# Hybrid gated-linear and softmax attention layer with routed mixture of experts

A Trainium2 kernel in raw Bass, and a series of changes to it. Each change is traced through the code, then its result is given.

The sync engine streams weights through six `raw` slots; the scalar engine rounds each unit to `hi`, the vector engine forms the remainder `lo`, and the tensor engine multiplies both, with `hi_ready`, `lo_ready` and `units_used` counting the units. After the attention heads and the output projection, the vector engine routes tokens, writes `nrounds` and raises `routed`. The expert loop runs `n_rounds` times over `E` experts with up to 64 token rows each, using `pick` to gather rows and `bank[0]` to `bank[5]` for results. Scattering lags one expert behind: pass `n` scatters the rows of expert `n - 1`, and the first pass uses row number `BIG`, which the bounds check drops. The counts `idx_ready`, `y_ready`, `scattered` and `idn_ready` order `idx`, `yrow` and `idn` between the pool and vector engines.

## The inputs

The reference program's inputs, by name, type and shape:

~~~text
x: float32 [1, 256, 2048]
meta_tokens: float32 [16, 2048]
norm1_g: float32 [1, 2048]
w_in: float32 [1, 2048, 6168]
b_fox_f: float32 [1, 8]
gla_w_gate2: float32 [1, 16, 512]
gla_b_gate: float32 [1, 512]
gla_norm_g: float32 [1, 256]
fox_norm_g: float32 [1, 128]
w_out: float32 [1, 2048, 2048]
norm2_g: float32 [1, 2048]
w_router_group: float32 [1, 2048, 4]
b_router_group: float32 [1, 4]
w_router_expert: float32 [1, 4, 2048, 8]
b_router_expert: float32 [1, 4, 8]
w_exp_gate: float32 [1, 4, 8, 2048, 512]
w_exp_up: float32 [1, 4, 8, 2048, 512]
w_exp_down: float32 [1, 4, 8, 512, 2048]
norm_f_g: float32 [2048]
~~~

## The kernel

This version passes the check below. Parts that the changes do not touch are left out, as marked.

~~~python
from contextlib import ExitStack
import concourse.bass as bass
from concourse import mybir
F32 = mybir.dt.float32
F32R = mybir.dt.float32r
U32 = mybir.dt.uint32
ALU = mybir.AluOpType
ACT = mybir.ActivationFunctionType
AX = mybir.AxisListType.X
P = 128
EPS = 1e-6
GLA_TAU = 16.0
CHUNK = 64
SLOTS = 64
RAW = 6
SPLIT = 2
UNIT = 2048
BIG = 4096.0
LOWEST = -3.4028234663852886e38
def hybrid_layer(nc, x, meta_tokens, norm1_g, w_in, b_fox_f, gla_w_gate2, gla_b_gate, gla_norm_g,
                 fox_norm_g, w_out, norm2_g, w_router_group, b_router_group, w_router_expert,
                 b_router_expert, w_exp_gate, w_exp_up, w_exp_down, norm_f_g, out):
    _, SEQ, D = x.shape
    META = meta_tokens.shape[0]
    L = META + SEQ
    KD = D // P
    TT = SEQ // P
    GH = gla_w_gate2.shape[2] // P
    DV = gla_norm_g.shape[1]
    VH = DV // P
    FH = b_fox_f.shape[1]
    HD = fox_norm_g.shape[1]
    G, E8 = w_router_expert.shape[1], w_router_expert.shape[3]
    E = G * E8
    FE = w_exp_gate.shape[4]
    RANK = gla_w_gate2.shape[1]
    NCH = SEQ // CHUNK
    QSCALE = float(P) ** -0.5
    FOX_COLS = 3 * FH * HD
    GLA_COL0 = FOX_COLS + FH
    GLA_BLOCKS = GH + GH + GH * VH + GH * VH
    Z_COL = GLA_COL0 + GLA_BLOCKS * P
    NB = GLA_BLOCKS + FOX_COLS // P
    GQ, GK, GV, GR = 0, GH, 2 * GH, 2 * GH + GH * VH
    FQ = GLA_BLOCKS
    FK, FV = FQ + FH, FQ + 2 * FH
    Z_AT = 32
    U_IN = 1
    U_OUT = U_IN + NB
    NOUT = (D // 512) * (D // 512)
    U_EXP = U_OUT + NOUT
    PER = 12
# ... lines 53 to 59 left out
    with ExitStack() as ctx:
        def sem(name):
            return ctx.enter_context(nc.semaphore(name))
        class Area:
            def __init__(self, at):
                self.at = at
            def __call__(self, name, shape, dt=F32):
                size = 4
                for n in shape[1:]:
                    size *= n
                t = nc.alloc_sbuf_tensor_at(name, shape, dt, offset=self.at)
                self.at += (size + 31) // 32 * 32
                assert self.at <= SBUF_END, name
                return t
        SBUF_END = nc.sbuf_top
# ... lines 75 to 78 left out
        resid = keep("resid", [P, TT, D])
        ident = keep("ident", [P, P])
        above = keep("above", [P, P])
        chunkm = keep("chunkm", [P, P])
# ... lines 83 to 119 left out
        st = head("st", [P, NCH, DV])
        qs = [head(f"qs{i}", [P, SEQ]) for i in range(2)]
        pr = head("pr", [P, TT, L])
        pt = head("pt", [P, 3, P])
        ptm = head("ptm", [META, TT, P])
        vf = [head(f"vf{i}", [P, 1 + TT, HD]) for i in range(2)]
        junk = head("junk", [P, DV])
        zt = head("zt", [RANK, L])
        lowest = head("lowest", [P, P])
        reset = head("reset", [P, L])
        mix_area = Area(temp.at)
        mixh = mix_area("mixh", [P, KD, SEQ], F32R)
        mixl = mix_area("mixl", [P, KD, SEQ], F32R)
        ex = Area(keep.at)
        g2b = ex("g2b", [P, D])
        u2 = ex("u2", [P, TT, D])
        key = ex("key", [P, TT, E + 1])
        rowid = ex("rowid", [P, TT, E + 1])
        pick = ex("pick", [P, TT, SLOTS], F32R)
        idn = ex("idn", [SLOTS, 1], U32)
        idx = ex("idx", [SLOTS, 1], U32)
        nil = ex("nil", [SLOTS, 1], U32)
        empty = ex("empty", [P, 1])
        cw = ex("cw", [P, TT, 2])
        rounds = ex("rounds", [P, 4])
        limit = ex("limit", [P, 4])
        nrounds = ex("nrounds", [P, 1], U32)
        rt = {}
        for name, n in (("lg", G + E), ("gp", 8), ("gm", 8), ("gi", 8), ("ge", 8), ("oh", G), ("sel8", 8),
                        ("pe", 8), ("top", 8), ("ti", 8), ("eid", 2), ("m0", E), ("m1", E), ("mm", E), ("t32", E)):
            rt[name] = ex("rt_" + name, [P, TT, n])
        gix = ex("gix", [P, TT, 8], U32)
        tix = ex("tix", [P, TT, 8], U32)
        esum = ex("esum", [P, 32])
        u2_area = Area(ex.at)
        u2h = u2_area("u2h", [P, TT, D], F32R)
        u2l = u2_area("u2l", [P, TT, D], F32R)
        ex2 = Area(u2_area.at)
        yrow = ex2("yrow", [SLOTS, D])
        ylo = ex2("ylo", [SLOTS, D])
        xs = ex2("xs", [P, KD, 2 * SLOTS], F32R)
        hs = ex2("hs", [P, FE // P, 2 * SLOTS], F32R)
        glo = ex2("glo", [SLOTS, FE])
        gsum = ex2("gsum", [SLOTS, FE])
        ulo = ex2("ulo", [SLOTS, FE])
        usum = ex2("usum", [SLOTS, FE])
        u2t = Area(u2_area.at)("u2t", [P, KD, SEQ])
        fin = Area(ex.at)
        yk = fin("yk", [P, TT, 2, D])
        gfb = Area(keep.at)("gfb", [P, D])
        scratch = nc.dram_tensor("expert_rows", [2 * SEQ, D], F32)
        bank = [ctx.enter_context(nc.psum_tensor(f"bank{i}", [P, 512], F32)) for i in range(8)]
        masks_ready = sem("masks_ready")
        heads_consts = sem("heads_consts")
        params_in = sem("params_in")
# ... lines 175 to 235 left out
        route_d = sem("route_d")
        route_a = sem("route_a")
        ranks = sem("ranks")
        routed = sem("routed")
        pick_ready = sem("pick_ready")
        xs_mm = sem("xs_mm")
        xs_ready = sem("xs_ready")
        glo_ready = sem("glo_ready")
        gsum_ready = sem("gsum_ready")
        silu_e = sem("silu_e")
        ulo_ready = sem("ulo_ready")
        usum_ready = sem("usum_ready")
        h_ready = sem("h_ready")
        h_t = sem("h_t")
        hsh_ready = sem("hsh_ready")
        hsl_ready = sem("hsl_ready")
        idn_ready = sem("idn_ready")
        idx_ready = sem("idx_ready")
        ylo_ready = sem("ylo_ready")
        y_ready = sem("y_ready")
        scattered = sem("scattered")
        scatters = sem("scatters")
        yk_in = sem("yk_in")
        out_ready = sem("out_ready")
        stat_zero = sem("stat_zero")
        summed = sem("summed")
        idn_mm = sem("idn_mm")
        stand_in = sem("stand_in")
        key_moved = sem("key_moved")
        stored = sem("stored")
        def slot(c):
            return c % RAW
        def turn(c, m):
            return m + c // RAW
        def nth(c, m):
            return RAW * m + c
        def hi_unit(act, c, m=0):
            act.wait_ge(raw_in[slot(c)], 16 * (turn(c, m) + 1))
            if c == 0:
                act.wait_ge(narrow_in, 16)
            if c >= SPLIT:
                act.wait_ge(units_used, nth(c - SPLIT + 1, m))
            act.copy(hi[c % SPLIT][:, :], raw[slot(c)][:, :]).then_inc(hi_ready, 1)
        def lo_unit(dve, c, m=0):
            dve.wait_ge(hi_ready, nth(c + 1, m))
            if c >= SPLIT:
                dve.wait_ge(units_used, nth(c - SPLIT + 1, m))
            dve.tensor_tensor(lo[c % SPLIT][:, :], raw[slot(c)][:, :], hi[c % SPLIT][:, :].bitcast(F32),
                              ALU.subtract).then_inc(lo_ready, 1)
        def load_unit(sp, source, c, m=0):
            if c >= RAW:
                sp.wait_ge(lo_ready, nth(c - RAW + 1, m))
            n = source.shape[-1]
            sp.dma_start(raw[slot(c)][:, :].rearrange("p (k n) -> p k n", n=n),
                         source).then_inc(raw_in[slot(c)], 16)
        STRAIGHT = U_IN + RAW
        LOOPS = (NB - RAW) // RAW
        def part(w, k, n):
            return w[:, k * n:(k + 1) * n]
        def chunked(t):
            return t.rearrange("p h (c i) -> p h c i", i=CHUNK)
# ... lines 297 to 299 left out
        def _(sp):
            sp.dma_start(resid[:, :, :], x[0].rearrange("(t p) d -> p t d", p=P)).then_inc(x_in, 16)
            sp.dma_start(mn[:, :], meta_tokens).then_inc(x_in, 16)
            sp.dma_start(g1[:, :], norm1_g[0].rearrange("(p k) -> p k", k=KD)).then_inc(x_in, 16)
            sp.wait_ge(raw_zero, 1)
            narrow = raw[0][:, :].rearrange("p (k n) -> p k n", n=P)
            sp.dma_start(narrow[:, :, 0:FH], win[:, :, FOX_COLS:FOX_COLS + FH]).then_inc(raw_in[0], 16)
            sp.dma_start(narrow[:, :, Z_AT:Z_AT + RANK],
                         win[:, :, Z_COL:Z_COL + RANK]).then_inc(narrow_in, 16)
            for c in range(U_IN, STRAIGHT):
                load_unit(sp, win[:, :, GLA_COL0 + (c - U_IN) * P:GLA_COL0 + (c - U_IN + 1) * P], c)
            with sp.Fori(0, (GLA_BLOCKS - RAW) // RAW) as i:
                for j in range(RAW):
                    c = STRAIGHT + j
                    col = GLA_COL0 + (c - U_IN) * P + RAW * P * i
                    load_unit(sp, win[:, :, bass.ds(col, P)], c, i)
            with sp.Fori(0, (NB - GLA_BLOCKS) // RAW) as i:
                for j in range(RAW):
                    c = U_IN + GLA_BLOCKS + j
                    load_unit(sp, win[:, :, bass.ds(j * P + RAW * P * i, P)], c, i)
            for n in range(D // 512):
                for q in range(D // 512):
                    load_unit(sp, wout[q * 512:(q + 1) * 512, n * 512:(n + 1) * 512]
                              .rearrange("(k p) n -> p k n", p=P), U_OUT + n * (D // 512) + q)
            def expert(e, m):
                for w, first in ((wg, 0), (wu, 4)):
                    for q in range(4):
                        load_unit(sp, w[e, q * 512:(q + 1) * 512, :].rearrange("(k p) n -> p k n", p=P),
                                  U_EXP + first + q, m)
                for q in range(4):
                    load_unit(sp, wd[e, q * P:(q + 1) * P, :].rearrange("(k p) n -> p k n", p=P),
                              U_EXP + 8 + q, m)
            with sp.Fori(0, E) as e:
                expert(e, 2 * e)
            sp.wait_ge(routed, 1)
            n_rounds = sp.value_load(nrounds[0:1, 0:1], min_val=1, max_val=SEQ // SLOTS)
            with sp.If(n_rounds > 1):
                with sp.Fori(1, n_rounds) as r:
                    with sp.Fori(0, E) as e:
                        expert(e, 2 * E * r + 2 * e)
            sp.wait_ge(scattered, 16 * E * n_rounds + 16)
            rows = scratch[:, :].rearrange("(k t p) d -> p t k d", k=2, p=P)
            for t in range(TT):
                for k in range(2):
                    sp.dma_start(yk[:, t, k, :], rows[:, t, k, :]).then_inc(yk_in, 16)
            out_rows = out[0].rearrange("(t p) d -> p t d", p=P)
            for t in range(TT):
                sp.wait_ge(out_ready, t + 1)
                sp.dma_start(out_rows[:, t, :], u2[:, t, :]).then_inc(stored, 16)
            sp.wait_ge(stored, 16 * TT)
        @block.gpsimd
        def _(pool):
            pool.memset(ones[:, :], 1.0).then_inc(masks_ready, 1)
            pool.wait_ge(masks_ready, 1)
            pool.affine_select(out=ident[:, :], in_=ones[:, 0:P], pattern=[[1, P]], compare_op=ALU.is_equal,
                               fill=0.0, base=0, channel_multiplier=-1).then_inc(masks_ready, 1)
            pool.affine_select(out=above[:, :], in_=ones[:, 0:P], pattern=[[1, P]], compare_op=ALU.is_gt,
                               fill=0.0, base=0, channel_multiplier=-1).then_inc(masks_ready, 1)
            pool.affine_select(out=chunkm[:, :], in_=ones[:, 0:P], pattern=[[1, P]], compare_op=ALU.is_ge,
                               fill=0.0, base=0, channel_multiplier=-1).then_inc(masks_ready, 1)
            pool.wait_ge(masks_ready, 4)
            pool.memset(chunkm[0:CHUNK, CHUNK:P], 0.0).then_inc(masks_ready, 1)
            pool.iota(count[:, :], [[1, CHUNK + 1]], base=0, channel_multiplier=0,
                      allow_small_or_imprecise_dtypes=True).then_inc(masks_ready, 1)
            pool.iota(rowno[:, :], [[0, 1]], base=0, channel_multiplier=1,
                      allow_small_or_imprecise_dtypes=True).then_inc(masks_ready, 1)
            for dst, src in ((gbias[:, :], gla_b_gate[0].rearrange("(h p) -> p h", p=P)),
                             (ggain[:, :], gla_norm_g[0].rearrange("(h p) -> p h", p=P)),
                             (fgain[:, :], fox_norm_g[0].rearrange("(p a) -> p a", a=1)),
                             (wgate2[:, :], gla_w_gate2[0]),
                             (fbias[:, :], b_fox_f[0].rearrange("(p a) -> p a", a=1))):
                pool.dma_start(dst, src, allow_slow_non_contiguous=True).then_inc(params_in, 16)
            pool.dma_start(wr[:, :, 0:G], w_router_group[0].rearrange("(p k) n -> p k n", k=KD)).then_inc(routers_in, 16)
            for g in range(G):
                pool.dma_start(wr[:, :, G + g * E8:G + (g + 1) * E8],
                               w_router_expert[0, g].rearrange("(p k) n -> p k n", k=KD)).then_inc(routers_in, 16)
            pool.dma_start(br[:, 0:G], b_router_group[0:1, :].broadcast_to([P, G])).then_inc(routers_in, 16)
            pool.dma_start(br[:, G:G + E], b_router_expert[0].rearrange("(a g) e -> a (g e)", a=1)
                           .broadcast_to([P, E])).then_inc(routers_in, 16)
            pool.wait_ge(units_used, U_OUT)
            pool.memset(sel[:, :, :], 1.0).then_inc(heads_consts, 1)
            pool.memset(reset[:, :], 1.0).then_inc(heads_consts, 1)
            pool.memset(a2[0][:, :, :], 0.0).then_inc(heads_consts, 1)
            pool.memset(a2[1][:, :, :], 0.0).then_inc(heads_consts, 1)
            pool.wait_ge(heads_consts, 4)
            pool.affine_select(out=sel[:, :, :], in_=sel[:, :, :], pattern=[[1, FH], [0, P]],
                               compare_op=ALU.is_equal, fill=0.0, base=0,
                               channel_multiplier=-1).then_inc(heads_consts, 1)
            pool.memset(reset[:, 0:1], 0.0).then_inc(heads_consts, 1)
            for n in range(NCH):
                pool.memset(reset[:, META + n * CHUNK:META + n * CHUNK + 1], 0.0).then_inc(heads_consts, 1)
            pool.wait_ge(mixl_ready, KD)
            pool.dma_start(g2b[:, :], norm2_g[0:1, :].broadcast_to([P, D])).then_inc(routers_in, 16)
            pool.memset(rt["gp"][:, :, :], LOWEST).then_inc(masks_ready, 1)
            pool.memset(key[:, :, E:E + 1], 0.0).then_inc(masks_ready, 1)
            pool.memset(rowid[:, :, E:E + 1], 0.0).then_inc(masks_ready, 1)
            pool.memset(nil[:, :], 0).then_inc(masks_ready, 1)
            for i in range(4):
                pool.memset(limit[:, i:i + 1], float(SLOTS * i)).then_inc(masks_ready, 1)
            pool.wait_ge(u2_ready, TT)
            pool.dma_start(gfb[:, :], norm_f_g.rearrange("(a d) -> a d", a=1).broadcast_to([P, D])).then_inc(routers_in, 16)
            pool.wait_ge(routed, 1)
            pool.tensor_copy(idx[:, :], empty[0:SLOTS, :]).then_inc(idx_ready, 1)
            n_rounds = pool.value_load(nrounds[0:1, 0:1], min_val=1, max_val=SEQ // SLOTS)
            def scatter():
                pool.indirect_dma_start(scratch[:, :], bass.IndirectOffsetOnAxis(ap=idx[:, 0:1], axis=0),
                                        yrow[:, :], None, bounds_check=2 * SEQ - 1,
                                        oob_is_err=False).then_inc(scattered, 16)
            with pool.Fori(0, n_rounds) as r:
                with pool.Fori(0, E) as e:
                    n = E * r + e
                    pool.wait_ge(y_ready, 4 * n + 4)
                    pool.wait_ge(idx_ready, n + 1)
                    pool.sem_inc(scatters, 1)
                    scatter()
                    pool.wait_ge(scattered, 16 * n + 16)
                    pool.wait_ge(idn_ready, n + 1)
                    pool.tensor_tensor(idx[:, :], idn[:, :], nil[:, :], ALU.add).then_inc(idx_ready, 1)
            pool.wait_ge(y_ready, 4 * E * n_rounds + 4)
            pool.wait_ge(idx_ready, E * n_rounds + 1)
            pool.sem_inc(scatters, 1)
            scatter()
        @block.scalar
        def _(act):
            steps = [0]
            def own(ins):
                steps[0] += 1
                ins.then_inc(act_step, 1)
                act.wait_ge(act_step, steps[0])
            def root(n, src, dst):
                act.wait_ge(root_in, n)
                act.activation(dst, src, ACT.Sqrt).then_inc(root_out, 1)
            act.wait_ge(x_in, 48)
            act.wait_ge(stat_zero, 1)
            for t in range(TT):
                own(act.activation(xjunk[:, :], resid[:, t, :], ACT.Square, accum_out=stat[:, t:t + 1]))
            act.activation(xjunk[0:META, :], mn[:, :], ACT.Square, accum_out=stat[0:META, TT:TT + 1]).then_inc(sums_ready, 1)
            root(1, stat2[:, 0:TT + 1], stat[:, 0:TT + 1])
            hi_unit(act, 0)
            for k in range(KD):
                act.wait_ge(xt_ready, k + 1)
                act.activation(uh[:, k, :], bank[k % 4][:, 0:L], ACT.Copy,
                               scale=g1[:, k:k + 1]).then_inc(uh_ready, 1)
            hi_unit(act, 1)
            def proj_copy(c, m=0):
                act.wait_ge(units_used, nth(c + 1, m))
                act.copy(proj[:, c - U_IN + RAW * m, :] if isinstance(m, int) else
                         proj[:, bass.ds(c - U_IN + RAW * m, 1), :].rearrange("p a l -> p (a l)"),
                         bank[c % 2][:, 0:L]).then_inc(proj_out, 1)
# ... lines 449 to 475 left out
            def gla_v(h):
                act.wait_ge(kv_t, h + 1)
                if h:
                    act.wait_ge(o_g, h)
                own(act.copy(vn[0:META, 0, :], bank[2][0:META, 0:DV]))
                own(act.copy(vn[:, 1, :], bank[2][:, DV:2 * DV]))
                act.copy(vn[:, 2, :], bank[3][:, 0:DV]).then_inc(v_ready, 1)
# ... lines 483 to 498 left out
            def fox_exp(h):
                act.wait_ge(bias_f, h + 1)
                if h:
                    act.wait_ge(p_t, h)
                for t in range(TT):
                    w = META + (t + 1) * P
                    ins = act.activation(pr[:, t, 0:w], bank[2 + t][:, 0:w], ACT.Exp, bias=rs[:, h, 4 + t:5 + t],
                                         accum_out=rs[:, h, 6 + t:7 + t])
                ins.then_inc(p_ready, 1)
            def fox_v(h):
                act.wait_ge(vf_t, h + 1)
                if h >= 2:
                    act.wait_ge(o_f, h - 1)
                own(act.copy(vf[h % 2][0:META, 0, :], bank[6][0:META, 0:HD]))
                act.copy(vf[h % 2][:, 1:3, :].rearrange("p a b -> p (a b)"), bank[6][:, HD:3 * HD]).then_inc(vf_ready, 1)
            def fox_pt(h):
                act.wait_ge(p_t, h + 1)
                if h:
                    act.wait_ge(o_f, h)
                act.copy(pt[:, :, :].rearrange("p a b -> p (a b)"), bank[4][:, 0:3 * P]).then_inc(pt_a, 1)
# ... lines 519 to 572 left out
            def gathered(q, before):
                act.wait_ge(xs_mm, before + q + 1)
                act.copy(xs[:, 4 * q:4 * q + 4, :].rearrange("p k s -> p (k s)"),
                         bank[6 + q % 2][:, :]).then_inc(xs_ready, 1)
            def result_lo(n):
                act.wait_ge(units_used, nth(U_EXP, 2 * n))
                for q in range(4):
                    act.copy(ylo[:, 512 * q:512 * (q + 1)], bank[2 + q][SLOTS:P, :]).then_inc(ylo_ready, 1)
            act.wait_ge(routed, 1)
            act.wait_ge(stand_in, 1)
            n_rounds = act.value_load(nrounds[0:1, 0:1], min_val=1, max_val=SEQ // SLOTS)
            with act.Fori(0, n_rounds) as r:
                for q in range(4):
                    gathered(q, 4 * (E + 1) * r)
                with act.Fori(0, E) as e:
                    n = E * r + e
                    for j in range(PER):
# ... lines 590 to 601 left out
                        if j == 7:
                            act.wait_ge(gsum_ready, n + 1)
                            act.activation(glo[:, :], gsum[:, :], ACT.Silu).then_inc(silu_e, 1)
                        if j == 9:
                            act.wait_ge(h_t, n + 1)
# ... lines 607 to 616 left out
        def _(dve):
            steps = [0]
            def own(ins):
                steps[0] += 1
                ins.then_inc(dve_step, 1)
                dve.wait_ge(dve_step, steps[0])
            def mean_eps(dst, src, n):
                dve.tensor_scalar(dst, src, 1.0 / n, EPS, ALU.mult, ALU.add).then_inc(root_in, 1)
            dve.memset(stat[:, :], 0.0).then_inc(stat_zero, 1)
            dve.memset(raw[0][:, :], 0.0).then_inc(raw_zero, 1)
# ... lines 627 to 716 left out
            def gla_k(h):
                dve.wait_ge(kv_t, h + 1)
                if h:
                    dve.wait_ge(upd_g, h)
                own(dve.tensor_copy(kln[0:META, 0, :], bank[1][0:META, 0:P]))
                dve.tensor_copy(kln[:, 1:3, :].rearrange("p a b -> p (a b)"), bank[1][:, P:3 * P]).then_inc(k_ready, 1)
            def gla_states(h):
                dve.wait_ge(upd_g, h + 1)
                if h:
                    dve.wait_ge(o_g, h)
                own(dve.tensor_copy(st[:, 0, :], upd[0]))
                for n in range(1, NCH):
                    ins = dve.scalar_tensor_tensor(
                        out=st[:, n, :], in0=st[:, n - 1, :], scalar=dec[:, h, n - 1:n],
                        in1=upd[n], op0=ALU.mult, op1=ALU.add)
                    if n < NCH - 1:
                        own(ins)
                ins.then_inc(st_ready, 1)
# ... lines 735 to 738 left out
            def fox_q(h):
                if h >= 2:
                    dve.wait_ge(scores_f, h - 1)
                dve.tensor_scalar(qs[h % 2][:, :], proj[:, FQ + h, META:L], QSCALE, None, ALU.mult).then_inc(q_ready, 1)
            def fox_mask(h):
                dve.wait_ge(scores_f, h + 1)
                for t in range(TT):
                    own(dve.copy_predicated(bank[2 + t][:, META + t * P:META + (t + 1) * P],
                                            above[:, :].bitcast(U32), lowest[:, :]))
                    own(dve.tensor_reduce(rs[:, h, t:t + 1], bank[2 + t][:, 0:META + (t + 1) * P], AX, ALU.max))
                own(dve.tensor_tensor(rs[:, h, 2:4], rs[:, h, 0:2], cq[:, :, h], ALU.add))
                dve.tensor_tensor(rs[:, h, 4:6], cq[:, :, h], rs[:, h, 2:4], ALU.subtract).then_inc(bias_f, 1)
            def fox_pt_meta(h):
                dve.wait_ge(p_t, h + 1)
                if h:
                    dve.wait_ge(o_f, h)
                dve.tensor_copy(ptm[:, :, :].rearrange("p a b -> p (a b)"), bank[5][0:META, 0:TT * P]).then_inc(pt_d, 1)
# ... lines 756 to 778 left out
            dve.wait_ge(sq_f, FH)
            own(dve.tensor_scalar(ss[:, 0:TT * GH], ss[:, 0:TT * GH], 1.0 / DV, EPS, ALU.mult, ALU.add))
            mean_eps(ss[:, TT * GH:], ss[:, TT * GH:], HD)
            dve.wait_ge(root_out, 2)
# ... lines 783 to 811 left out
            def residual(n):
                dve.wait_ge(units_used, U_OUT + (D // 512) * (n + 1))
                for t in range(TT):
                    r = resid[:, t, 512 * n:512 * (n + 1)]
                    ins = dve.tensor_tensor(r, bank[2 * (n % 2) + t][:, :], r, ALU.add)
                    if t < TT - 1:
                        ins.then_inc(dve_step, 1)
                        steps[0] += 1
                ins.then_inc(resid_ready, 1)
            for c in range(U_OUT + 2, U_EXP):
                lo_unit(dve, c)
                if (c - U_OUT) % 4 == 1 and c - U_OUT > 4:
                    residual((c - U_OUT) // 4 - 1)
            residual(D // 512 - 1)
            dve.wait_ge(sums_ready, 2)
            mean_eps(stat2[:, 0:TT], stat[:, 0:TT], D)
            dve.wait_ge(root_out, 3)
            own(dve.reciprocal(stat2[:, 0:TT], stat[:, 0:TT]))
            dve.wait_ge(routers_in, 16 * (G + 4))
            for t in range(TT):
                dve.scalar_tensor_tensor(out=u2[:, t, :], in0=resid[:, t, :], scalar=stat2[:, t:t + 1],
                                         in1=g2b[:, :], op0=ALU.mult, op1=ALU.mult).then_inc(u2_ready, 1)
            for t in range(TT):
                dve.wait_ge(u2h_ready, t + 1)
                dve.wait_ge(u2_ready, t + 1)
                dve.tensor_tensor(u2l[:, t, :], u2[:, t, :], u2h[:, t, :].bitcast(F32),
                                  ALU.subtract).then_inc(u2l_ready, 1)
            dve.wait_ge(logits, 1)
            dve.wait_ge(masks_ready, 15)
            lg = rt["lg"]
            own(dve.tensor_tensor(lg[:, :, :], bank[5][:, 0:TT * 64].rearrange("p (t n) -> p t n", t=TT)[:, :, 0:G + E],
                                  br[:, None, :].broadcast_to([P, TT, G + E]), ALU.add))
            own(dve.tensor_copy(rt["gp"][:, :, 0:G], lg[:, :, 0:G]))
            for t in range(TT):
                own(dve.max(rt["gm"][:, t, :], rt["gp"][:, t, :]))
                own(dve.max_index(gix[:, t, :], rt["gm"][:, t, :], rt["gp"][:, t, :]))
            dve.tensor_scalar(esum[:, 0:TT], rt["gm"][:, :, 0], -1.0, None, ALU.mult).then_inc(route_d, 1)
            own(dve.tensor_copy(rt["gi"][:, :, :], gix[:, :, :]))
            for t in range(TT):
                own(dve.tensor_scalar(rt["oh"][:, t, :], count[:, 0:G], rt["gi"][:, t, 0:1], None, ALU.is_equal))
            own(dve.tensor_tensor(rt["t32"][:, :, :].rearrange("p t (g e) -> p t g e", g=G),
                                  lg[:, :, G:].rearrange("p t (g e) -> p t g e", g=G),
                                  rt["oh"][:, :, :, None].broadcast_to([P, TT, G, E8]), ALU.mult))
            own(dve.tensor_reduce(rt["sel8"][:, :, :], rt["t32"][:, :, :].rearrange("p t (g e) -> p t e g", g=G),
                                  AX, ALU.add))
            own(dve.tensor_reduce(esum[:, 8:10], rt["sel8"][:, :, :], AX, ALU.max))
            dve.tensor_scalar(esum[:, 4:6], esum[:, 8:10], -1.0, None, ALU.mult).then_inc(route_d, 1)
            dve.wait_ge(route_a, 2)
            own(dve.reciprocal(esum[:, 10:12], esum[:, 2:4]))
            own(dve.reciprocal(esum[:, 12:14], esum[:, 6:8]))
# ... lines 862 to 866 left out
            own(dve.tensor_copy(rt["ti"][:, :, :], tix[:, :, :]))
            own(dve.tensor_tensor(esum[:, 14:16], rt["top"][:, :, 0], rt["top"][:, :, 1], ALU.add))
            own(dve.reciprocal(esum[:, 16:18], esum[:, 14:16]))
            own(dve.tensor_tensor(cw[:, :, :], rt["top"][:, :, 0:2],
# ... lines 871 to 873 left out
            for t in range(TT):
                own(dve.scalar_tensor_tensor(out=rt["eid"][:, t, :], in0=rt["gi"][:, t, 0:1].broadcast_to([P, 2]),
                                             scalar=float(E8), in1=rt["ti"][:, t, 0:2], op0=ALU.mult, op1=ALU.add))
                for k in range(2):
                    own(dve.tensor_scalar(rt[f"m{k}"][:, t, :], count[:, 0:E], rt["eid"][:, t, k:k + 1], None,
                                          ALU.is_equal))
            dve.tensor_tensor(rt["mm"][:, :, :], rt["m0"][:, :, :], rt["m1"][:, :, :], ALU.add).then_inc(route_d, 1)
            for t in range(TT):
                for k in range(2):
                    own(dve.tensor_scalar(esum[:, 20 + 2 * t + k:21 + 2 * t + k], rowno[:, :],
                                          float(k * SEQ + t * P) - BIG, None, ALU.add))
                own(dve.tensor_scalar(rt["t32"][:, t, :], rt["m1"][:, t, :], esum[:, 21 + 2 * t:22 + 2 * t], None, ALU.mult))
                own(dve.scalar_tensor_tensor(out=rowid[:, t, 0:E], in0=rt["m0"][:, t, :],
                                             scalar=esum[:, 20 + 2 * t:21 + 2 * t], in1=rt["t32"][:, t, :],
                                             op0=ALU.mult, op1=ALU.add))
            own(dve.memset(empty[:, :], BIG))
            dve.wait_ge(ranks, 1)
            dve.wait_ge(route_d, 3)
            for t in range(TT):
                own(dve.scalar_tensor_tensor(out=key[:, t, 0:E], in0=bank[6][:, 64 * t:64 * t + E], scalar=1.0,
                                             in1=rt["mm"][:, t, :], op0=ALU.add, op1=ALU.mult))
            own(dve.tensor_reduce(esum[:, 18:19], bank[6][:, 2 * 64:2 * 64 + E], AX, ALU.max))
            own(dve.tensor_scalar(rounds[:, :], limit[:, :], esum[:, 18:19], None, ALU.is_lt))
            own(dve.tensor_reduce(esum[:, 19:20], rounds[:, :], AX, ALU.add))
            dve.tensor_copy(nrounds[:, :], esum[:, 19:20]).then_inc(routed, 1)
            dve.wait_ge(routed, 1)
            def picked(e):
                for t in range(TT):
                    ins = dve.tensor_scalar(pick[:, t, :], count[:, 1:SLOTS + 1], key[:, t, bass.ds(e, 1)], None,
                                            ALU.is_equal)
                    if t == TT - 1:
                        ins.then_inc(pick_ready, 1)
            def result(n, q):
                dve.wait_ge(ylo_ready, 4 * n + q + 1)
                s = slice(512 * q, 512 * (q + 1))
                dve.tensor_tensor(yrow[:, s], bank[2 + q][0:SLOTS, :], ylo[:, s], ALU.add).then_inc(y_ready, 1)
            n_rounds = dve.value_load(nrounds[0:1, 0:1], min_val=1, max_val=SEQ // SLOTS)
            with dve.Fori(0, n_rounds) as r:
                picked(0)
                with dve.Fori(0, E) as e:
                    n = E * r + e
                    for j in range(PER):
                        if j == 9:
                            dve.wait_ge(ulo_ready, n + 1)
                            dve.tensor_tensor(usum[:, :], bank[1][0:SLOTS, :], ulo[:, :], ALU.add).then_inc(usum_ready, 1)
                            dve.wait_ge(silu_e, n + 1)
                            dve.wait_ge(usum_ready, n + 1)
                            dve.tensor_tensor(gsum[:, :], glo[:, :], usum[:, :], ALU.mult).then_inc(h_ready, 1)
                        lo_unit(dve, U_EXP + j, 2 * n)
                        if j == 1:
                            dve.wait_ge(idx_ready, n + 1)
                            result(n, 0)
                            result(n, 1)
# ... lines 927 to 929 left out
                        if j == 5:
                            dve.wait_ge(glo_ready, n + 1)
                            dve.tensor_tensor(gsum[:, :], bank[0][0:SLOTS, :], glo[:, :], ALU.add).then_inc(gsum_ready, 1)
                        if j == 6:
                            dve.wait_ge(idn_mm, n + 1)
                            dve.tensor_tensor(idn[:, :], bank[7][0:SLOTS, 0:1], empty[0:SLOTS, :], ALU.add).then_inc(idn_ready, 1)
                            picked(e + 1)
                        if j == 9:
# ... lines 938 to 942 left out
                dve.wait_ge(pick_ready, (E + 1) * r + E + 1)
                dve.tensor_scalar(key[:, :, :], key[:, :, :], -float(SLOTS), None, ALU.add).then_inc(key_moved, 1)
                dve.wait_ge(key_moved, r + 1)
            dve.wait_ge(idx_ready, E * n_rounds + 1)
            for q in range(4):
                result(E * n_rounds, q)
            dve.wait_ge(routers_in, 16 * (G + 5))
            dve.wait_ge(yk_in, 16 * TT * 2)
            for t in range(TT):
                own(dve.scalar_tensor_tensor(out=resid[:, t, :], in0=yk[:, t, 0, :], scalar=cw[:, t, 0:1],
                                             in1=resid[:, t, :], op0=ALU.mult, op1=ALU.add))
                dve.scalar_tensor_tensor(out=resid[:, t, :], in0=yk[:, t, 1, :], scalar=cw[:, t, 1:2],
                                         in1=resid[:, t, :], op0=ALU.mult, op1=ALU.add).then_inc(summed, 1)
            for t in range(TT):
                dve.wait_ge(sums_ready, 3 + t)
# ... lines 958 to 963 left out
        def _(pe):
            pe.wait_ge(masks_ready, 7)
            pe.wait_ge(xn_ready, TT + 1)
            for k in range(KD):
# ... lines 968 to 974 left out
            def block_unit(c, m=0, out=None):
                pe.wait_ge(lo_ready, nth(c + 1, m))
                h, l = hi[c % SPLIT], lo[c % SPLIT]
                for k in range(KD):
                    pe.matmul(out, part(h, k, P), uh[:, k, :], start=(k == 0), stop=False)
                    pe.matmul(out, part(h, k, P), ul[:, k, :], start=False, stop=False)
                    ins = pe.matmul(out, part(l, k, P), uh[:, k, :], start=False, stop=(k == KD - 1))
                ins.then_inc(units_used, 1)
# ... lines 983 to 1004 left out
            def tokens(t):
                return slice(META + t * P, META + (t + 1) * P)
# ... lines 1007 to 1073 left out
            def fox_transpose(h):
# ... lines 1075 to 1081 left out
                pe.transpose(bank[4][:, P:2 * P], pr[:, 1, tokens(0)], ident[:, :])
                pe.transpose(bank[4][:, 2 * P:3 * P], pr[:, 1, tokens(1)], ident[:, :]).then_inc(p_t, 1)
            def fox_values(h):
                pe.wait_ge(pt_a, h + 1)
# ... lines 1086 to 1107 left out
            for k in range(KD):
# ... lines 1109 to 1118 left out
                for t in range(TT):
                    ins = pe.transpose(bank[k % 4][:, t * P:(t + 1) * P], src[t], ident[:, :])
                ins.then_inc(mix_t, 1)
            pe.wait_ge(mixl_ready, KD)
# ... lines 1123 to 1140 left out
            for i in range(KD // 2):
                if i >= 4:
                    pe.wait_ge(u2t_a, i - 3)
                for j in range(2):
                    for t in range(TT):
                        ins = pe.transpose(bank[i % 4][:, j * SEQ + t * P:j * SEQ + (t + 1) * P],
                                           u2[:, t, 2 * i + j::KD], ident[:, :])
                ins.then_inc(u2_t, 1)
            pe.wait_ge(u2t_a, KD // 2)
# ... lines 1150 to 1156 left out
            mm = rt["mm"]
            pe.matmul(bank[6][:, 0:E], above[:, :], mm[:, 0, :], start=True, stop=True)
            pe.matmul(bank[6][:, 64:64 + E], above[:, :], mm[:, 1, :], start=True, stop=False)
            pe.matmul(bank[6][:, 64:64 + E], ones[:, 0:P], mm[:, 0, :], start=False, stop=True)
            for t in range(TT):
                ins = pe.matmul(bank[6][:, 128:128 + E], ones[:, 0:P], mm[:, t, :], start=(t == 0), stop=(t == TT - 1))
            ins.then_inc(ranks, 1)
            def gather(q, before):
                if q >= 2:
                    pe.wait_ge(xs_ready, before + q - 1)
                for kk in range(4):
                    for lohi, u in enumerate((u2h, u2l)):
                        k = 4 * q + kk
                        for t in range(TT):
                            ins = pe.matmul(bank[6 + q % 2][:, (2 * kk + lohi) * SLOTS:(2 * kk + lohi + 1) * SLOTS],
                                            u[:, t, k * P:(k + 1) * P], pick[:, t, :], start=(t == 0), stop=(t == TT - 1))
                ins.then_inc(xs_mm, 1)
            def expert_unit(c, m, outs, lhs, first, last):
                pe.wait_ge(lo_ready, nth(c + 1, m))
                for i, (o, k) in enumerate(zip(outs, lhs)):
                    pe.matmul(o[:, :], k, part(hi[c % SPLIT], i, 512), start=first(i), stop=False)
                    ins = pe.matmul(o[:, :], k, part(lo[c % SPLIT], i, 512), start=False, stop=last(i))
                ins.then_inc(units_used, 1)
            pe.wait_ge(u2l_ready, TT)
            pe.wait_ge(routed, 1)
            for q in range(4):
                ins = pe.matmul(bank[2 + q][:, :], ident[:, :], u2[:, 0, 0:512], start=True, stop=True)
            ins.then_inc(stand_in, 1)
            n_rounds = pe.value_load(nrounds[0:1, 0:1], min_val=1, max_val=SEQ // SLOTS)
            with pe.Fori(0, n_rounds) as r:
                pe.wait_ge(pick_ready, (E + 1) * r + 1)
                for q in range(4):
                    gather(q, 4 * (E + 1) * r)
                with pe.Fori(0, E) as e:
                    n = E * r + e
                    m = 2 * n
                    pe.wait_ge(xs_ready, 4 * (n + r + 1))
                    for w in range(2):
                        for q in range(4):
                            expert_unit(U_EXP + 4 * w + q, m, [bank[w]] * 4,
                                        [xs[:, 4 * q + i, :] for i in range(4)],
                                        lambda i: q == 0 and i == 0, lambda i: q == 3 and i == 3)
                        if w == 0:
                            for t in range(TT):
                                ins = pe.matmul(bank[7][0:SLOTS, 0:1], pick[:, t, :].bitcast(F32),
                                                rowid[:, t, bass.ds(e, 1)], start=(t == 0), stop=(t == TT - 1))
                            ins.then_inc(idn_mm, 1)
                    pe.wait_ge(pick_ready, n + r + 2)
                    gather(0, 4 * (n + r + 1))
                    pe.wait_ge(idn_ready, n + 1)
                    gather(1, 4 * (n + r + 1))
                    pe.wait_ge(h_ready, n + 1)
                    for k in range(FE // P):
                        ins = pe.matmul(bank[0][:, k * SLOTS:(k + 1) * SLOTS], gsum[:, k * P:(k + 1) * P],
                                        ident[0:SLOTS, 0:SLOTS], start=True, stop=True)
                    ins.then_inc(h_t, 1)
                    pe.wait_ge(hsh_ready, n + 1)
                    pe.wait_ge(hsl_ready, n + 1)
                    pe.wait_ge(y_ready, 4 * n + 4)
                    for q in range(4):
                        expert_unit(U_EXP + 8 + q, m, bank[2:6], [hs[:, q, :]] * 4,
                                    lambda i: q == 0, lambda i: q == 3)
                        if q == 0:
                            gather(2, 4 * (n + r + 1))
                            gather(3, 4 * (n + r + 1))
                pe.wait_ge(xs_ready, 4 * (E + 1) * r + 4 * (E + 1))
_INS = ['x', 'meta_tokens', 'norm1_g', 'w_in', 'b_fox_f', 'gla_w_gate2', 'gla_b_gate', 'gla_norm_g',
        'fox_norm_g', 'w_out', 'norm2_g', 'w_router_group', 'b_router_group', 'w_router_expert',
        'b_router_expert', 'w_exp_gate', 'w_exp_up', 'w_exp_down', 'norm_f_g']
def kernel(**inputs):
    import numpy as _np
    import concourse.bacc as _bacc
    from concourse import mybir as _mybir
    from concourse.bass_utils import run_bass_kernel_spmd as _run
    nc = _bacc.Bacc("TRN2", target_bir_lowering=False, num_devices=1)
    arrays, args = {}, []
    for name in _INS:
        a = _np.ascontiguousarray(inputs[name])
        arrays[f"in_{name}_dram"] = a
        args.append(nc.dram_tensor(f"in_{name}_dram", a.shape, _mybir.dt.from_np(a.dtype), kind="ExternalInput").ap())
    shape = inputs["x"].shape
    args.append(nc.dram_tensor("out_dram", shape, _mybir.dt.float32, kind="ExternalOutput").ap())
# ... lines 1239 to 1242 left out
~~~

## The check

Each version is built for the chip and then run in the instruction-level simulator with its race detector on. The run must end, and the outputs must be finite and agree with the reference within bounds. A version can fail by a data race (a PSUM bank conflict among them), a semaphore race, a deadlock, NaN or inf, wrong values, a read of memory that it has not written, or a refusal by the build. The simulator fills memory that was never written with NaN and refuses most reads of bytes that still belong to an earlier tile.

## Change 1, to the kernel above

~~~diff
--- before.py
+++ after.py
@@ -138,7 +138,6 @@
         pick = ex("pick", [P, TT, SLOTS], F32R)
         idn = ex("idn", [SLOTS, 1], U32)
         idx = ex("idx", [SLOTS, 1], U32)
-        nil = ex("nil", [SLOTS, 1], U32)
         empty = ex("empty", [P, 1])
         cw = ex("cw", [P, TT, 2])
         rounds = ex("rounds", [P, 4])
@@ -254,7 +253,6 @@
         ylo_ready = sem("ylo_ready")
         y_ready = sem("y_ready")
         scattered = sem("scattered")
-        scatters = sem("scatters")
         yk_in = sem("yk_in")
         out_ready = sem("out_ready")
         stat_zero = sem("stat_zero")
@@ -393,7 +391,6 @@
             pool.memset(rt["gp"][:, :, :], LOWEST).then_inc(masks_ready, 1)
             pool.memset(key[:, :, E:E + 1], 0.0).then_inc(masks_ready, 1)
             pool.memset(rowid[:, :, E:E + 1], 0.0).then_inc(masks_ready, 1)
-            pool.memset(nil[:, :], 0).then_inc(masks_ready, 1)
             for i in range(4):
                 pool.memset(limit[:, i:i + 1], float(SLOTS * i)).then_inc(masks_ready, 1)
             pool.wait_ge(u2_ready, TT)
@@ -408,16 +405,15 @@
             with pool.Fori(0, n_rounds) as r:
                 with pool.Fori(0, E) as e:
                     n = E * r + e
+                    pool.wait_ge(idx_ready, n + 1)
                     pool.wait_ge(y_ready, 4 * n + 4)
-                    pool.wait_ge(idx_ready, n + 1)
-                    pool.sem_inc(scatters, 1)
                     scatter()
                     pool.wait_ge(scattered, 16 * n + 16)
                     pool.wait_ge(idn_ready, n + 1)
-                    pool.tensor_tensor(idx[:, :], idn[:, :], nil[:, :], ALU.add).then_inc(idx_ready, 1)
+                    pool.tensor_copy(idx[:, :], idn[:, :]).then_inc(idx_ready, 1)
+            pool.wait_ge(idx_ready, E * n_rounds + 1)
             pool.wait_ge(y_ready, 4 * E * n_rounds + 4)
-            pool.wait_ge(idx_ready, E * n_rounds + 1)
-            pool.sem_inc(scatters, 1)
+            pool.wait_ge(routed, 1)
             scatter()
         @block.scalar
         def _(act):
@@ -837,7 +833,7 @@
                 dve.tensor_tensor(u2l[:, t, :], u2[:, t, :], u2h[:, t, :].bitcast(F32),
                                   ALU.subtract).then_inc(u2l_ready, 1)
             dve.wait_ge(logits, 1)
-            dve.wait_ge(masks_ready, 15)
+            dve.wait_ge(masks_ready, 14)
             lg = rt["lg"]
             own(dve.tensor_tensor(lg[:, :, :], bank[5][:, 0:TT * 64].rearrange("p (t n) -> p t n", t=TT)[:, :, 0:G + E],
                                   br[:, None, :].broadcast_to([P, TT, G + E]), ALU.add))
@@ -1206,9 +1202,10 @@
                     pe.wait_ge(idn_ready, n + 1)
                     gather(1, 4 * (n + r + 1))
                     pe.wait_ge(h_ready, n + 1)
+                    pe.wait_ge(masks_ready, 7)
                     for k in range(FE // P):
-                        ins = pe.matmul(bank[0][:, k * SLOTS:(k + 1) * SLOTS], gsum[:, k * P:(k + 1) * P],
-                                        ident[0:SLOTS, 0:SLOTS], start=True, stop=True)
+                        ins = pe.transpose(bank[0][:, k * SLOTS:(k + 1) * SLOTS], gsum[:, k * P:(k + 1) * P],
+                                           ident[0:SLOTS, 0:SLOTS])
                     ins.then_inc(h_t, 1)
                     pe.wait_ge(hsh_ready, n + 1)
                     pe.wait_ge(hsl_ready, n + 1)
~~~

The change drops `nil` and `scatters`, copies `idn` into `idx` with `tensor_copy`, lowers the `masks_ready` wait to 14, reorders and adds waits, and turns `gsum` with `pe.transpose` instead of `pe.matmul`. Two things are to be checked: whether the remaining `masks_ready` increments total 14 with every memset covered, and whether `pe.transpose` leaves in `bank[0]` the values that the identity `pe.matmul` left.

The pool engine raises `masks_ready` for the memset of `ones`, three `affine_select` calls, the memset inside `chunkm` and two `iota` calls: 7. Later come `rt["gp"]`, `key[:, :, E:E + 1]`, `rowid[:, :, E:E + 1]` and four columns of `limit`: 7 more, since the increment of `nil` leaves with its buffer. The total is 14, so `dve.wait_ge(masks_ready, 14)` opens once all these writes have completed.

Each `gsum[:, k * P:(k + 1) * P]` is [64, 128], and each call fills its own 64 columns of `bank[0]`. The Trainium skill, page "TensorE: Matmul & The Clock Gate", gives a transpose as `out = in.T @ identity`, which is the product the matmul formed. The elements are 4-byte floats and nothing accumulates, so the four slices hold the same values.

`nil` held 0, so `tensor_copy` delivers the same row numbers as the addition. No printed line waits on `scatters`. The `idx_ready` and `y_ready` waits both still precede `scatter()`, in either order, and `routed` at 1 was already awaited before the loop.

Verdict: it passes the check.

Result: the version passed the check.

## Change 2, on top of change 1

~~~diff
--- before.py
+++ after.py
@@ -395,8 +395,8 @@
                 pool.memset(limit[:, i:i + 1], float(SLOTS * i)).then_inc(masks_ready, 1)
             pool.wait_ge(u2_ready, TT)
             pool.dma_start(gfb[:, :], norm_f_g.rearrange("(a d) -> a d", a=1).broadcast_to([P, D])).then_inc(routers_in, 16)
-            pool.wait_ge(routed, 1)
-            pool.tensor_copy(idx[:, :], empty[0:SLOTS, :]).then_inc(idx_ready, 1)
+            pool.wait_ge(routed, 2)
+            pool.tensor_copy(idx[:, :], idn[:, :]).then_inc(idx_ready, 1)
             n_rounds = pool.value_load(nrounds[0:1, 0:1], min_val=1, max_val=SEQ // SLOTS)
             def scatter():
                 pool.indirect_dma_start(scratch[:, :], bass.IndirectOffsetOnAxis(ap=idx[:, 0:1], axis=0),
~~~

Before its loops, the pool engine now waits for `routed` at 2 instead of 1 and fills `idx` from `idn` instead of from `empty`. Two things are to be checked: whether `routed` is incremented to 2 without depending on anything the pool engine does after this wait, and whether `idn` has been written with the intended row numbers when this first copy reads it.

`dve.tensor_copy(nrounds[:, :], esum[:, 19:20]).then_inc(routed, 1)` stands outside every loop and brings `routed` to 1. The vector engine's own `dve.wait_ge(routed, 1)` passes and it enters the expert loop. At `n` = 0, `j` = 1 it has raised `lo_ready` to `U_EXP + 2` and meets `dve.wait_ge(idx_ready, n + 1)`, asking for 1. The first increment of `idx_ready` is the pool engine's copy, one line behind `pool.wait_ge(routed, 2)`.

The pool engine therefore stands at 1 of 2, and the vector engine at 0 of 1. The tensor engine needs `lo_ready` at `U_EXP + 3` for its third expert unit and stops; the sync engine needs the same count to load unit `U_EXP + 8` and stops too. No other instruction raises `routed`, so the pool engine's wait for 2 is never met, and the engines behind it stay where they stand.

`idn` is first written at `j == 6`, behind the `idx_ready` wait of `j == 1`. The copy that must raise `idx_ready` to 1 would thus read `idn` before any write. That second fault lies one line after the wait, so the wait is met first.

Verdict: it deadlocks.

Result: the version deadlocked.

~~~text
DeadlockException: Deadlock detected!
simulate(): machine quiescent with 23 timeline(s) still parked — deadlock:
  core 0 I-1193: parked on SemWait { wait: SyncWait { sync_type: semaphore, id: 115, ant_name: Some("units_used"), wait_mode: sem_ge_reg, wait_value: None, wait_reg: Some("Activation_tmp_1190") }, receive_overhead_ns: 8 }
  core 0 I-1196: parked on DeviceAcquire { device: Engine { engine: Activation, component: WAIT_STAGE }, role: OTHER, parts: DeviceParts { mask: 65535, mode: 0 } }
  core 0 I-380: parked on SemWait { wait: SyncWait { sync_type: semaphore, id: 114, ant_name: Some("lo_ready"), wait_mode: sem_ge_reg, wait_value: None, wait_reg: Some("SP_tmp_377") }, receive_overhead_ns: 0 }
[cut]
~~~

## Change 3, on top of change 1

~~~diff
--- before.py
+++ after.py
@@ -407,9 +407,11 @@
                     n = E * r + e
                     pool.wait_ge(idx_ready, n + 1)
                     pool.wait_ge(y_ready, 4 * n + 4)
+                    pool.wait_ge(routed, 1)
                     scatter()
                     pool.wait_ge(scattered, 16 * n + 16)
                     pool.wait_ge(idn_ready, n + 1)
+                    pool.wait_ge(routed, 1)
                     pool.tensor_copy(idx[:, :], idn[:, :]).then_inc(idx_ready, 1)
             pool.wait_ge(idx_ready, E * n_rounds + 1)
             pool.wait_ge(y_ready, 4 * E * n_rounds + 4)
@@ -1202,10 +1204,9 @@
                     pe.wait_ge(idn_ready, n + 1)
                     gather(1, 4 * (n + r + 1))
                     pe.wait_ge(h_ready, n + 1)
-                    pe.wait_ge(masks_ready, 7)
                     for k in range(FE // P):
-                        ins = pe.transpose(bank[0][:, k * SLOTS:(k + 1) * SLOTS], gsum[:, k * P:(k + 1) * P],
-                                           ident[0:SLOTS, 0:SLOTS])
+                        ins = pe.matmul(bank[0][:, k * SLOTS:(k + 1) * SLOTS], gsum[:, k * P:(k + 1) * P],
+                                        ident[0:SLOTS, 0:SLOTS], start=True, stop=True)
                     ins.then_inc(h_t, 1)
                     pe.wait_ge(hsh_ready, n + 1)
                     pe.wait_ge(hsl_ready, n + 1)
~~~

The change adds two waits for `routed` at 1 in the pool engine's scatter loop, removes the `masks_ready` wait before `gsum` is turned, and replaces `pe.transpose` with `pe.matmul` against `ident`. Two things are to be checked: whether `ident` is ordered before these matmuls by an earlier wait, and whether each `start=True` matmul leaves the earlier slices of `bank[0]` intact.

The tensor engine's block opens with `pe.wait_ge(masks_ready, 7)`. The pool engine's first seven increments are `ones`, `ident`, `above`, `chunkm`, the memset in `chunkm`, `count` and `rowno`; its eighth stands behind `pool.wait_ge(units_used, U_OUT)` and `pool.wait_ge(mixl_ready, KD)`. A count of 7 therefore includes the write of `ident`, and the count only grows. The removed wait repeated a condition this stream had already met. `gsum` itself is ordered by `pe.wait_ge(h_ready, n + 1)`.

The four matmuls write columns 0 to 63, 64 to 127, 128 to 191 and 192 to 255 of `bank[0]`, each with `start=True, stop=True`. The Trainium skill, page "PSUM — Partial Sum Buffer", states that such a first matmul clears the written bits of the bank and leaves the data. Each slice is written by one matmul and awaits no later addition, so the earlier slices keep their values. Multiplying by `ident[0:SLOTS, 0:SLOTS]` yields each slice of `gsum` turned.

The two new `routed` waits ask for 1, which the pool engine already awaited before loading `n_rounds`.

Verdict: it passes the check.

Result: the version passed the check.
